# A change to a kernel

A Trainium2 kernel in Tile. Each change is traced through the code before it is run; then its result is given, and at the end why.

## The inputs

From the reference program:

~~~python
D_MODEL = 1024
BATCH = 1
SEQ = 512
DEPTH = 2
GROUP_W = D_MODEL // 2
HEAD_DIM = 64
N_HEADS = GROUP_W // HEAD_DIM
D_MIX = 3 * GROUP_W
NORM_EPS = 1e-6
DECAY_LORA = 64
ICL_LORA = 64
RWKV_IN = 3 * GROUP_W + DECAY_LORA + ICL_LORA
GN_EPS = 64e-5
CONV_W = 4
LRU_C = 8.0
Q_LORA = D_MODEL // 4
KV_LORA = D_MODEL // 8
QK_NOPE = 64
QK_ROPE = 32
V_DIM = HEAD_DIM
ROPE_BASE = 10000.0
Q_BLOCK = 128
SPLITS = (RWKV_IN, GROUP_W, GROUP_W, GROUP_W, Q_LORA, KV_LORA, QK_ROPE, GROUP_W)
D_IN = RWKV_IN + GROUP_W + GROUP_W + GROUP_W + Q_LORA + KV_LORA + QK_ROPE + GROUP_W
kernel_name = "hybrid_rwkv7_rglru_mla_heads"
~~~

The reference program's inputs, by name, type and shape:

~~~text
x: float32 [1, 512, 1024]
ln_g: float32 [2, 1024]
w_in: float32 [2, 1024, 4128]
rwkv_mu: float32 [2, 1664]
rwkv_w0: float32 [2, 512]
rwkv_w2: float32 [2, 64, 512]
rwkv_a0: float32 [2, 512]
rwkv_a2: float32 [2, 64, 512]
rwkv_k_k: float32 [2, 512]
rwkv_k_a: float32 [2, 512]
rwkv_r_k: float32 [2, 8, 64]
rwkv_lnx_g: float32 [2, 512]
rwkv_lnx_b: float32 [2, 512]
lru_conv_w: float32 [2, 4, 512]
lru_conv_b: float32 [2, 512]
lru_ga_w: float32 [2, 8, 64, 64]
lru_ga_b: float32 [2, 512]
lru_gx_w: float32 [2, 8, 64, 64]
lru_gx_b: float32 [2, 512]
lru_lam: float32 [2, 512]
lru_out_g: float32 [2, 512]
mla_q_norm_g: float32 [2, 256]
mla_w_uq: float32 [2, 256, 768]
mla_kv_norm_g: float32 [2, 128]
mla_w_ukv: float32 [2, 128, 1024]
mla_out_g: float32 [2, 512]
w_out: float32 [2, 1536, 1024]
final_g: float32 [1024]
~~~

## The kernel

This version passes the check below. Parts that the changes do not touch are left out, as marked.

~~~python
from contextlib import ExitStack
import concourse.bass as bass
import concourse.tile as tile
from concourse import mybir
from concourse._compat import with_exitstack
F32 = mybir.dt.float32
F32R = mybir.dt.float32r
BF16 = mybir.dt.bfloat16
I32 = mybir.dt.int32
AF = mybir.ActivationFunctionType
ALU = mybir.AluOpType
AX = mybir.AxisListType
PSUM = bass.MemoryType.PSUM
T = 512
D = 1024
DEPTH = 2
NH = 8
EPS = 1e-6
GN_EPS = 64e-5
LAT = 416
NEG = -1e30
EH = 0.6065306597126334
_VEC = [
    ("mu", 13), ("w0", 4), ("a0", 4), ("k_k", 4), ("k_a", 4), ("r_k", 4), ("lnx_g", 4), ("lnx_b", 4),
    ("cw", 16), ("cb", 4), ("ga_b", 4), ("gx_b", 4), ("lam", 4), ("out_g", 4), ("mla_g", 4), ("qn_g", 2), ("kvn_g", 1),
]
VO = {}
_o = 0
for _n, _c in _VEC:
    VO[_n] = _o
    _o += _c
NV = _o
_CST = [("ident", 128), ("bones", 128), ("amask", 128), ("cen", 128), ("kcos", 128), ("ksin", 128)]
CO = {}
_o = 0
for _n, _c in _CST:
    CO[_n] = (_o, _o + _c)
    _o += _c
NCST = _o
@with_exitstack
def body(ctx, tc, x, wc, wl, wo, w2a2, gagx, wuq, wukv, vec, ln_g, fin_g, cst, out, depth=DEPTH):
    nc = tc.nc
    V, A, G = nc.vector, nc.scalar, nc.gpsimd
    P1 = ctx.enter_context(tc.tile_pool(name="p1", bufs=1))
    SB = ctx.enter_context(tc.tile_pool(name="sb", bufs=1))
    PS = ctx.enter_context(tc.tile_pool(name="ps", bufs=1, space=PSUM))
    DR = ctx.enter_context(tc.tile_pool(name="dr", bufs=1, space=bass.MemoryType.DRAM))
    cnt = [0]
    WA, WB, WC, WD = 1000, 2, 3, 4
    def tl(tag, shape, dt=F32, bufs=1):
        cnt[0] += 1
        return SB.tile(list(shape), dt, tag=tag, name=f"{tag}_{cnt[0]}", bufs=bufs)
    def g2(shape=(128, 512)):
        return tl("g2", shape, F32, bufs=11)
    def c2(shape=(128, 512), dt=F32):
        return tl("c2", shape, dt, bufs=8)
    def c4(shape, dt=F32):
        return tl("c4", shape, dt, bufs=10)
    def c8(shape):
        return tl("c8", shape, F32, bufs=1)
    def am(shape):
        return tl("am", shape, F32, bufs=2)
    def sm(shape):
        return tl("sm", shape, F32, bufs=24)
    def ps(shape=(128, 512)):
        cnt[0] += 1
        return PS.tile(list(shape), F32, tag="ps", name=f"ps_{cnt[0]}", bufs=2)
    def ck(shape=(128, 512)):
        cnt[0] += 1
        return PS.tile(list(shape), F32, tag="ck", name=f"ck_{cnt[0]}", bufs=2)
    def acc(shape=(128, 512)):
        cnt[0] += 1
        return PS.tile(list(shape), F32, tag="acc", name=f"acc_{cnt[0]}", bufs=4)
    def spill():
        cnt[0] += 1
        return DR.tile([128, 512], F32, name=f"dr_{cnt[0]}")
    last = [None]
    cur = [None]
    SETS = {"S": "sigmoid_and_others", "E": "natural_log_exp_and_others", "Q": "sqrt_and_others"}
    NOSYNC = mybir.DependencyInfo(mybir.DependencyClass.NoSync, mybir.DependencyReason.DATA)
    def chained(ins):
        ins = getattr(ins, "ins", ins)
        if last[0] is not None:
            tc.add_manual_dep(ins, last[0].name, NOSYNC, reason="table order")
        last[0] = ins
    class Ordered:
        last = None
        on = False
        def keep(self):
            self.on, self.last = True, None
        def free(self):
            self.on = False
        def queue(self, ins):
            ins = getattr(ins, "ins", ins)
            if self.on:
                if self.last is not None:
                    tc.add_manual_dep(ins, self.last.name, NOSYNC, reason="issue order")
                self.last = ins
        def matmul(self, *a, **kw):
            self.queue(nc.tensor.matmul(*a, **kw))
        def transpose(self, *a, **kw):
            self.queue(nc.tensor.transpose(*a, **kw))
    PE = Ordered()
    def act(out, in_, func, **kw):
        st = {AF.Sigmoid: "S", AF.Tanh: "S", AF.Sqrt: "Q"}.get(func, "E")
        if cur[0] != st:
            chained(A.preload_act_table_set(SETS[st]))
            cur[0] = st
        chained(A.activation(out=out, in_=in_, func=func, **kw))
    def copy(out, in_, **kw):
        A.activation(out=out, in_=in_, func=AF.Copy, **kw)
    C = P1.tile([128, NCST], F32, name="C")
# ... lines 113 to 115 left out
    def norm_gains(g):
        gb = c4([128, D])
        nc.sync.dma_start(out=gb, in_=g.partition_broadcast(128))
        return gb
    def x_load(tt):
        h[tt] = c4([128, D])
        for n in range(2):
            (nc.sync, nc.scalar)[n].dma_start(out=h[tt][:, n * 512:(n + 1) * 512], in_=hsrc[tt, n])
    x_load(0)
    nc.sync.dma_start(out=C[:, 0:128], in_=cst[:, 0:128])
    grow = c4([1, D])
    nc.sync.dma_start(out=grow, in_=ln_g[0:1, :])
    vecs = P1.tile([128, DEPTH, NV], F32, name="vecs")
    nc.sync.dma_start(out=vecs, in_=vec)
    for tt in range(1, 4):
        x_load(tt)
    nc.sync.dma_start(out=C[:, 128:NCST], in_=cst[:, 128:NCST])
    def cc(n):
        return C[:, CO[n][0]:CO[n][1]]
    ident, bones, amask, cen = cc("ident"), cc("bones"), cc("amask"), cc("cen")
    kcos = cc("kcos").rearrange("p (n c) -> p n c", n=4)
    ksin = cc("ksin").rearrange("p (n c) -> p n c", n=4)
    identb = P1.tile([128, 128], BF16, name="identb")
    cmaskb = P1.tile([128, 128], BF16, name="cmaskb")
    cmk = g2([128, 128])
    nc.sync.dma_start(out=cmk, in_=cst[:, NCST + 1024:NCST + 1152])
    ones2 = P1.tile([128, 2], F32, name="ones2")
    G.memset(ones2, 1.0)
    smask = P1.tile([128, 8, 64], F32, name="smask")
    G.memset(smask, 1.0)
    G.memset(smask[:, :, 0:1], 0.0)
    omu = P1.tile([128, DEPTH, 13], F32, name="omu")
    def rsqrt(ms, shape, tag=None):
        y, t = [tl(tag, shape, bufs=2) if tag else sm(shape) for _ in range(2)]
        V.tensor_scalar(out=y.bitcast(I32), in0=ms.bitcast(I32), scalar1=1, scalar2=None, op0=ALU.logical_shift_right)
        V.tensor_scalar(out=y.bitcast(I32), in0=y.bitcast(I32), scalar1=-1.0, scalar2=float(0x5F3759DF), op0=ALU.mult, op1=ALU.add)
        for _ in range(3):
            V.tensor_tensor(out=t, in0=y, in1=y, op=ALU.mult)
            V.scalar_tensor_tensor(out=t, in0=t, scalar=-0.5, in1=ms, op0=ALU.mult, op1=ALU.mult)
            V.scalar_tensor_tensor(out=y, in0=t, scalar=1.5, in1=y, op0=ALU.add, op1=ALU.mult)
        return y
    def f(ap):
        return ap.bitcast(F32)
    def split(src, H, L, eng_l=None):
        copy(H, src)
        return (eng_l or V).tensor_tensor(out=L, in0=src, in1=f(H), op=ALU.subtract)
    wn = [0]
    wmod = [4]
    def weights(src, n=512):
        raw = tl("wr", [128, n], F32, bufs=3)
        nc.sync.dma_start(out=raw, in_=src)
        H = tl("wH", [128, n], F32R, bufs=4)
        L = tl("wL", [128, n], F32R, bufs=4)
        wn[0] += 1
        split(raw, H, L, V if wn[0] % wmod[0] == 0 else G)
        return H, L
    def mm3(o, a, b, start, stop):
        PE.matmul(o, a[0], b[0], start=start, stop=False)
        PE.matmul(o, a[0], b[1], start=False, stop=False)
        PE.matmul(o, a[1], b[0], start=False, stop=stop)
    def h_half(tt, n):
        if n == 0:
            hss[tt] = sm([128, 2])
        junk = g2()
        A.activation(out=junk, in_=h[tt][:, n * 512:(n + 1) * 512], func=AF.Square, scale=1.0 / 32.0, accum_out=hss[tt][:, n:n + 1])
    def h_rstd(tt):
        ms = sm([128, 1])
        V.scalar_tensor_tensor(out=ms, in0=hss[tt][:, 0:1], scalar=EPS, in1=hss[tt][:, 1:2], op0=ALU.add, op1=ALU.add)
        y, t = sm([128, 1]), sm([128, 1])
        act(y, ms, AF.Ln)
        act(y, y, AF.Exp, scale=-0.5)
        V.tensor_tensor(out=t, in0=y, in1=y, op=ALU.mult)
        V.scalar_tensor_tensor(out=t, in0=t, scalar=-0.5, in1=ms, op0=ALU.mult, op1=ALU.mult)
        V.scalar_tensor_tensor(out=y, in0=t, scalar=1.5, in1=y, op0=ALU.add, op1=ALU.mult)
        return y
    sp8 = P1.tile([128, DEPTH, 4], F32, name="sp8")
    nsp8 = P1.tile([128, DEPTH, 4], F32, name="nsp8")
# ... lines 193 to 195 left out
        V.scalar_tensor_tensor(out=l0, in0=lam, scalar=-1.0, in1=lam, op0=ALU.mult, op1=ALU.min)
        act(l1, l0, AF.Exp)
        V.tensor_scalar(out=l2, in0=l1, scalar1=2.0, scalar2=None, op0=ALU.add)
        V.reciprocal(out=l3, in_=l2)
        V.tensor_tensor(out=l1, in0=l1, in1=l3, op=ALU.mult)
        V.tensor_tensor(out=l2, in0=l1, in1=l1, op=ALU.mult)
        V.tensor_scalar(out=l3, in0=l2, scalar1=1.0 / 17.0, scalar2=1.0 / 15.0, op0=ALU.mult, op1=ALU.add)
# ... lines 203 to 205 left out
        V.tensor_tensor(out=l3, in0=l3, in1=l1, op=ALU.mult)
        V.tensor_scalar(out=l0, in0=lam, scalar1=-1.0, scalar2=0.0, op0=ALU.mult, op1=ALU.max)
        V.scalar_tensor_tensor(out=l0, in0=l3, scalar=2.0, in1=l0, op0=ALU.mult, op1=ALU.add)
        V.tensor_scalar(out=sp8, in0=l0, scalar1=8.0, scalar2=None, op0=ALU.mult)
        V.tensor_scalar(out=nsp8, in0=l0, scalar1=-8.0, scalar2=None, op0=ALU.mult)
    def norm_start(l, gb):
        xn[l] = (tl("xH", [128, 8, T], F32R), tl("xL", [128, 8, T], F32R), gb)
    def norm_gain(l, tt, n):
        hg[tt, n] = g2()
        (G, V)[n].tensor_tensor(out=hg[tt, n], in0=h[tt][:, n * 512:(n + 1) * 512], in1=xn[l][2][:, n * 512:(n + 1) * 512], op=ALU.mult)
    def norm_tile(l, tt):
        xH, xL, _ = xn[l]
        dg = tl("xt", [128, 128])
        V.tensor_scalar(out=dg, in0=ident, scalar1=h_rstd(tt), scalar2=None, op0=ALU.mult)
# ... lines 220 to 227 left out
    def final_tile(tt):
        rs = h_rstd(tt)
        for n in range(2):
            y = hg[tt, n]
            if n:
                V.tensor_scalar(out=y, in0=y, scalar1=rs, scalar2=None, op0=ALU.mult)
            else:
                copy(y, y, scale=rs)
            (nc.sync, nc.scalar)[n].dma_start(out=ov[:, tt, n * 512:(n + 1) * 512], in_=y)
    def one_layer(l):
        def vc(n, j):
            o = VO[n] + j
            return vecs[:, l, o:o + 1]
        xH, xL, _ = xn[l]
        def xk(k):
            return xH[:, k, :], xL[:, k, :]
        def proj(j, halves=False):
            if halves:
                o = acc()
                W = [weights(wc[l, j, :, 4 * hf:4 * hf + 4, :].rearrange("p k c -> p (k c)")) for hf in range(2)]
# ... lines 248 to 258 left out
        def proj_parts(j):
            o = acc()
            def part(hf):
                H, L = weights(wc[l, j, :, 4 * hf:4 * hf + 4, :].rearrange("p k c -> p (k c)"))
                for k in range(4):
                    s = slice(k * 128, (k + 1) * 128)
                    kk = 4 * hf + k
                    mm3(o, (H[:, s], L[:, s]), xk(kk), kk == 0, kk == 7)
            return o, [lambda: part(0), lambda: part(1)]
        def gate_raw(j, o=None):
            o = o or proj(j)
            z = g2()
            copy(z, o)
            return z
        def silu(z):
            s = g2()
            act(s, z, AF.Sigmoid)
            G.tensor_tensor(out=z, in0=z, in1=s, op=ALU.mult)
            return z
        def gate(j, o=None):
            return silu(gate_raw(j, o))
        def token_sums(sq):
            o = ck([128, 8])
            for tt in range(4):
                PE.matmul(o[:, 2 * tt:2 * tt + 2], sq[:, tt * 128:(tt + 1) * 128], ones2, start=True, stop=True)
            return o
        def mix_rstd(s):
            ms = sm([128, 8])
            V.tensor_scalar(out=ms, in0=s, scalar1=1.0 / 512.0, scalar2=EPS, op0=ALU.mult, op1=ALU.add)
            return rsqrt(ms, [128, 8])
        def ysplit(y, eng=None):
            t = c4([128, 2, T], F32R)
            split(y, t[:, 0, :], t[:, 1, :], eng or V)
            return t
        def out_proj(m, y, rs, final):
            if final:
                if l + 1 < depth:
                    norm_start(l + 1, norm_gains(ln_g[l + 1]))
                else:
                    xn[depth] = (None, None, norm_gains(fin_g))
            for n in range(2):
                hps, os = {}, {}
                def start(tt):
                    hps[tt] = tl("hp", [128, 512], bufs=3)
                    nc.sync.dma_start(out=hps[tt], in_=hsrc[tt, n])
                    os[tt] = acc()
                def mm(tt, k, W):
                    c = slice(tt * 128, (tt + 1) * 128)
                    mm3(os[tt], (y[k][:, 0, c], y[k][:, 1, c]), W, k == 0, k == 3)
                def finish(tt):
                    o, hp = os[tt], hps[tt]
                    if final and n == 0:
                        h[tt] = c4([128, D])
                    hv = h[tt][:, n * 512:(n + 1) * 512] if final else hp
                    if rs is None:
                        V.tensor_tensor(out=hv, in0=o, in1=hp, op=ALU.add)
                    else:
                        V.scalar_tensor_tensor(out=hv, in0=o, scalar=rs[:, 2 * tt:2 * tt + 1], in1=hp, op0=ALU.mult, op1=ALU.add)
                    if not final or l + 1 < depth:
                        hd = spill()
                        nc.sync.dma_start(out=hd, in_=hv)
                        hsrc[tt, n] = hd
                    if final:
                        h_half(tt, n)
                        norm_gain(l + 1, tt, n)
                        if n == 1:
                            norm_tile(l + 1, tt) if l + 1 < depth else final_tile(tt)
                if final and n == 1:
                    W = [weights(wo[l, m, n, :, k, :]) for k in range(4)]
                    for tt in range(4):
                        start(tt)
                        for k in range(4):
                            mm(tt, k, W[k])
                        finish(tt)
                else:
                    for tt in range(4):
                        start(tt)
                    for k in range(4):
                        W = weights(wo[l, m, n, :, k, :])
                        for tt in range(4):
                            mm(tt, k, W)
                    for tt in range(4):
                        finish(tt)
        wmod[0] = WD
        def mixed(j, halves=False):
            o = proj(j, halves)
            pd = tl("hp", [128, T + 1], bufs=3)
            G.memset(pd[:, 0:1], 0.0)
            copy(pd[:, 1:T + 1], o, scale=vc("mu", j))
            m = g2()
            V.scalar_tensor_tensor(out=m, in0=o, scalar=omu[:, l, j:j + 1], in1=pd[:, 0:T], op0=ALU.mult, op1=ALU.add)
            return m
        w2, wa = c4([128, 2, T], F32R), c4([128, 2, T], F32R)
        wf = g2()
        nc.sync.dma_start(out=wf, in_=w2a2[l])
        split(wf, w2[:, 0, :], w2[:, 1, :], G)
        m = mixed(12, True)
        act(m[0:64, :], m[0:64, :], AF.Tanh)
        split(m, wa[:, 0, :], wa[:, 1, :])
        AM = [am([128, 32, 128]) for _ in range(2)]
        UV = tl("UV", [128, 4, 8, 128])
        PC = tl("PC", [128, 4, 8], bufs=2)
        BT, AR, AT, bonus = [], [], [], []
        def ch8(ap):
            return ap.rearrange("p (c s) -> p c s", c=8)
        def ch42(ap, par):
            return ap.rearrange("p (c e s) -> p c e s", c=4, e=2)[:, :, par, :]
        for grp in range(2):
            sig = {}
            for p in (2 * grp, 2 * grp + 1):
                c = slice(p * 128, (p + 1) * 128)
                for n, rr in (("w0", slice(0, 64)), ("a0", slice(64, 128))):
                    o = ps()
                    mm3(o, (w2[rr, 0, c], w2[rr, 1, c]), (wa[rr, 0, :], wa[rr, 1, :]), True, True)
                    s = g2()
                    act(s, o, AF.Sigmoid, bias=vc(n, p))
                    sig[n, p] = s
            for p in (2 * grp, 2 * grp + 1):
                r, k, v = mixed(p, p == 0), mixed(4 + p), mixed(8 + p)
                cl, a = sig["w0", p], sig["a0", p]
                V.tensor_tensor_scan(out=cl, data0=smask.rearrange("p c s -> p (c s)"), data1=cl, initial=0.0, op0=ALU.mult, op1=ALU.add)
                pw = g2([128, 8, 65])
                G.memset(pw[:, :, 0:1], 1.0)
                act(pw[:, :, 1:65], ch8(cl), AF.Exp, scale=-EH)
                Q = cl
                act(Q, cl, AF.Exp, scale=EH)
                sq = c2()
                A.activation(out=sq, in_=k, func=AF.Square, scale=vc("k_k", p))
                o = ps()
                PE.matmul(o, bones, sq, start=True, stop=True)
                V.tensor_scalar(out=sq, in0=o, scalar1=1e-24, scalar2=None, op0=ALU.max)
                y, t = g2(), c2()
# ... lines 391 to 400 left out
                V.scalar_tensor_tensor(out=b, in0=kk, scalar=256.0, in1=a, op0=ALU.mult, op1=ALU.mult)
                V.tensor_scalar(out=a, in0=a, scalar1=1.0, scalar2=vc("k_a", p), op0=ALU.subtract, op1=ALU.mult)
                V.scalar_tensor_tensor(out=k, in0=a, scalar=1.0, in1=k, op0=ALU.add, op1=ALU.mult)
                G.tensor_tensor(out=ch8(ar[:, 1, :]), in0=ch8(r), in1=pw[:, :, 1:65], op=ALU.mult)
                copy(PC[:, p, :], pw[:, :, 64])
                bk = c4([128, 8, 2, 64])
                for par in range(2):
                    G.tensor_tensor(out=bk[:, par::2, par, :], in0=ch42(b, par), in1=ch42(Q, par), op=ALU.mult)
                    G.tensor_tensor(out=bk[:, par::2, 1 - par, :], in0=ch42(k, par), in1=ch42(Q, par), op=ALU.mult)
                bo = r
                V.scalar_tensor_tensor(out=bo, in0=r, scalar=vc("r_k", p), in1=k, op0=ALU.mult, op1=ALU.mult)
                o = ps()
                PE.matmul(o, bones, bo, start=True, stop=True)
                V.tensor_tensor(out=bo, in0=o, in1=v, op=ALU.mult)
                A.activation(out=bo, in_=bo, func=AF.Identity, bias=vc("lnx_b", p))
                bd = spill()
                nc.sync.dma_start(out=bd, in_=bo)
                bonus.append(bd)
                for par in range(2):
                    for e in range(2):
                        rr = slice(e * 64, (e + 1) * 64)
                        o = ps([128, 4, 128])
                        for cp in range(4):
                            ch = 2 * cp + par
                            PE.matmul(o[:, cp, :].rearrange("p (x s) -> p x s", x=2), bk[rr, ch, :, :].rearrange("p x s -> p (x s)"),
                                      ar[rr, :, ch * 64:(ch + 1) * 64], start=True, stop=True)
                        V.tensor_tensor(out=AM[par][:, p * 8 + e * 4:p * 8 + e * 4 + 4, :], in0=o,
                                        in1=amask.unsqueeze(1).to_broadcast([128, 4, 128]), op=ALU.mult)
                o = ps()
                for cp in range(4):
                    PE.transpose(o[:, cp * 128:(cp + 1) * 128], ar[:, 0, cp * 128:(cp + 1) * 128], ident)
                at = c2([128, 4, 128])
                copy(at.rearrange("p a b -> p (a b)"), o)
                AT.append(at)
                bt = c4([128, 8, 128])
                for j in range(2):
                    o = ps()
                    for i in range(4):
                        PE.transpose(o[:, i * 128:(i + 1) * 128], bk[:, 4 * j + i, :, :].rearrange("p x s -> p (x s)"), ident)
                    copy(bt[:, 4 * j:4 * j + 4, :].rearrange("p a b -> p (a b)"), o)
                BT.append(bt)
                o = ps([128, 4, 128])
                for cp in range(4):
                    PE.matmul(o[64:128, cp, :], v[:, (2 * cp) * 64:(2 * cp + 1) * 64], cen, start=True, stop=True)
                    PE.matmul(o[0:64, cp, :], v[:, (2 * cp + 1) * 64:(2 * cp + 2) * 64], cen, start=True, stop=True)
                copy(UV[64:128, p, 0::2, :], o[64:128])
                copy(UV[0:64, p, 1::2, :], o[0:64])
                AR.append(ar)
        if l == 0:
            decay_rates()
        wmod[0] = WA
        gza = []
        for p in range(4):
            z = gate(13 + p)
            zd = spill()
            nc.sync.dma_start(out=zd, in_=z)
            gza.append(zd)
        gz = [gate(21 + j) for j in range(2)]
        yb = []
        stb = {}
        gw = tl("w2", [128, 2, 4, 64])
        nc.sync.dma_start(out=gw, in_=gagx[l])
        st = {}
        def lru_a(*js, o=None):
            for j in js:
                o = o or proj(17 + j)
                ub = g2([128, T + 3])
                G.memset(ub[:, 0:3], 0.0)
                copy(ub[:, 3:], o)
                xc = g2()
                A.activation(out=xc, in_=o, func=AF.Identity, scale=vc("cw", 12 + j), bias=vc("cb", j))
                for t in range(3):
                    V.scalar_tensor_tensor(out=xc, in0=ub[:, t:t + T], scalar=vc("cw", 4 * t + j), in1=xc, op0=ALU.mult, op1=ALU.add)
                gt = []
                for w in range(2):
                    o = ps()
                    for e in range(2):
                        hr = slice(64 * e, 64 * e + 64)
                        PE.matmul(o[hr, :], gw[hr, w, j, :], xc[hr, :], start=True, stop=True)
                    s = g2()
                    act(s, o, AF.Sigmoid, bias=vc("gx_b" if w else "ga_b", j))
                    gt.append(s)
                G.tensor_tensor(out=gt[1], in0=gt[1], in1=xc, op=ALU.mult)
                th = g2()
                act(th, gt[0], AF.Tanh, scale=sp8[:, l, j:j + 1])
                st[j] = (gt[0], gt[1], th)
                o = None
        def lru_b(*js):
            for j in js:
                a, bx, th = st[j]
                act(a, a, AF.Exp, scale=nsp8[:, l, j:j + 1])
                a2 = g2()
                G.tensor_tensor(out=a2, in0=a, in1=a, op=ALU.mult)
                V.scalar_tensor_tensor(out=a2, in0=a2, scalar=1.0, in1=th, op0=ALU.add, op1=ALU.mult)
                V.tensor_scalar(out=a2, in0=a2, scalar1=1.0e-34, scalar2=None, op0=ALU.max)
                st[j] += (a2,)
            for j in js:
                a, bx, th, a2 = st[j]
                act(a2, a2, AF.Sqrt)
                G.tensor_tensor(out=bx, in0=bx, in1=a2, op=ALU.mult)
                hs = th
                V.tensor_tensor_scan(out=hs, data0=a, data1=bx, initial=0.0, op0=ALU.mult, op1=ALU.add)
                sq = a2
                if j == 0:
                    stb[0] = tl("sqn", [128, T])
                    A.activation(out=stb[0], in_=hs, func=AF.Square)
                else:
                    A.activation(out=sq, in_=hs, func=AF.Square)
                    G.tensor_tensor(out=stb[0], in0=stb[0], in1=sq, op=ALU.add)
                V.scalar_tensor_tensor(out=hs, in0=hs, scalar=vc("out_g", j), in1=gz[j], op0=ALU.mult, op1=ALU.mult)
                yb.append(hs)
        X = c4([128, 32, 32])
        for q in range(4):
            par, blk = q // 2, q % 2
            rows = slice(32 * q, 32 * q + 32)
            V.transpose(out=X[rows].rearrange("p t s -> p (t s)"), in_=AM[par][rows, :, blk * 32:(blk + 1) * 32].rearrange("p s t -> p t s"))
        tm = tl("xt", [128, 240])
        for k in range(1, 31):
            n = 31 - k
            tv = tm[:, 0:n * k].rearrange("p (t s) -> p t s", t=n)
            V.tensor_tensor(out=tv, in0=X[:, k + 1:32, k:k + 1].to_broadcast([128, n, k]),
                            in1=X[:, k:k + 1, 0:k].to_broadcast([128, n, k]), op=ALU.mult)
            V.tensor_tensor(out=X[:, k + 1:32, 0:k], in0=X[:, k + 1:32, 0:k], in1=tv, op=ALU.add)
        V.memset(X.rearrange("p t s -> p (t s)")[:, 0:1024:33], 1.0)
        X1 = c4([128, 32, 32])
        V.transpose(out=X1.rearrange("p s y -> p (s y)"), in_=X.rearrange("p t s -> p s t"))
        TT = c8([128, 64, 32])
        for q in range(4):
            par, blk = q // 2, q % 2
            rows = slice(32 * q, 32 * q + 32)
            if blk == 1:
                G.memset(TT[rows, 0:32, :], 0.0)
            V.transpose(out=TT[rows, blk * 32:(blk + 1) * 32, :].rearrange("p t s -> p (t s)"), in_=X[rows].rearrange("p t s -> p (t s)"))
        PE.keep()
        gz.append(gate(23))
        PX = {}
        def fill(n):
            if n % 2 == 0:
                PX[n // 2] = proj_parts((24, 17, 18, 19)[n // 2])
            PX[n // 2][1][n % 2]()
            if n == 1:
                gz.append(gate(24, PX[0][0]))
            elif n % 2 and n < 6:
                PE.free()
                lru_a(n // 2 - 1, o=PX[n // 2][0])
                PE.on = True
        for hf in range(2):
            go = ck([128, 16, 32])
            for i in range(16):
                for par in range(2):
                    r0 = slice(64 * par, 64 * par + 32)
                    r1 = slice(64 * par + 32, 64 * par + 64)
                    sy = 16 * hf + i
                    PE.matmul(go[r1, i, :], AM[par][r0, sy, 32:64], X1[r0, :, sy], start=True, stop=True)
            gs = c2([128, 16, 32])
            for par in range(2):
                r1 = slice(64 * par + 32, 64 * par + 64)
                copy(gs[r1], go[r1])
            fill(hf)
            xo = ck([128, 32, 16])
            for i in range(16):
                for par in range(2):
                    r0 = slice(64 * par, 64 * par + 32)
                    r1 = slice(64 * par + 32, 64 * par + 64)
                    PE.matmul(xo[r0, :, i], gs[r1, i, :], TT[r1, 32:64, 16 * hf + i], start=True, stop=True)
            for par in range(2):
                r0 = slice(64 * par, 64 * par + 32)
                copy(TT[r0, 32:64, 16 * hf:16 * hf + 16], xo[r0])
        wmod[0] = WB
        U0 = [c4([128, 2, 8, 64]) for _ in range(2)]
        for p in range(4):
            o = ck([128, 8, 64])
            for e in range(2):
                for cp in range(4):
                    for par in range(2):
                        kr_ = slice(64 * (1 - par), 64 * (1 - par) + 64)
                        ur = slice(64 * par, 64 * par + 64)
                        PE.matmul(o[ur, e * 4 + cp, :], AM[par][kr_, p * 8 + e * 4 + cp, 0:64], UV[kr_, p, 2 * cp + par, e * 64:(e + 1) * 64],
                                  start=True, stop=True)
            t = c2([128, 8, 64])
            copy(t, o)
            fill(2 + p)
            o = ck([128, 8, 64])
            for i in range(8):
                for par in range(2):
                    ur = slice(64 * par, 64 * par + 64)
                    PE.matmul(o[ur, i, :], TT[ur, :, p * 8 + i], t[ur, i, :], start=True, stop=True)
            copy(U0[p // 2][:, p % 2, :, :], o)
        WT = {}
        for hf in range(2):
            o = [ck([128, 2, 4, 64]) for _ in range(2)]
            for pp in range(2):
                for cp in range(4):
                    for par, e in ((0, 0), (1, 1), (0, 1), (1, 0)):
                        ur = slice(64 * par, 64 * par + 64)
                        hr = slice(64 * e, 64 * e + 64)
                        PE.matmul(o[par][hr, pp, cp, :], AT[2 * hf + pp][ur, cp, e * 64:(e + 1) * 64],
                                  TT[ur, :, (2 * hf + pp) * 8 + e * 4 + cp], start=True, stop=True)
            for par in range(2):
                WT[hf, par] = c2([128, 2, 4, 64])
                copy(WT[hf, par], o[par])
            fill(6 + hf)
        PE.free()
        lru_b(0, 1)
        S = c8([128, 8, 4, 64])
        G.memset(S[:, 0, :, :], 0.0)
        for ch in range(8):
            cp, par = ch // 2, ch % 2
            ur = slice(64 * par, 64 * par + 64)
            for e in range(2):
                hr = slice(64 * e, 64 * e + 64)
                uo = ck([128, 4, 64])
                for p in range(4):
                    PE.matmul(uo[ur, p, :], WT[p // 2, par][hr, p % 2, cp, :], S[hr, ch, p, :], start=True, stop=True)
                for hf in range(2):
                    V.tensor_tensor(out=UV[ur, 2 * hf:2 * hf + 2, ch, e * 64:(e + 1) * 64], in0=uo[ur, 2 * hf:2 * hf + 2, :],
                                    in1=U0[hf][ur, :, e * 4 + cp, :], op=ALU.add)
            if ch < 7:
                so = ck([128, 4, 64])
                for p in range(4):
                    for e in range(2):
                        hr = slice(64 * e, 64 * e + 64)
                        hc = slice(e * 64, (e + 1) * 64)
                        PE.matmul(so[hr, p, :], BT[p][:, ch, hc], UV[:, p, ch, hc], start=True, stop=True)
                sn = S[:, ch + 1, :, :]
                V.tensor_tensor(out=sn, in0=so, in1=S[:, ch, :, :], op=ALU.add)
                V.tensor_tensor(out=sn, in0=sn, in1=PC[:, :, ch:ch + 1].to_broadcast([128, 4, 64]), op=ALU.mult)
        yts = []
        vr = tl("vr", [128, 4, 4, 2])
        for cp in range(4):
            yt = c2([128, 4, 2, 64])
            sq = c2([128, 4, 2, 64])
            for e in range(2):
                yo = ck([128, 4, 64])
                hr = slice(64 * e, 64 * e + 64)
                hc = slice(e * 64, (e + 1) * 64)
                for p in range(4):
                    for par in range(2):
                        ch = 2 * cp + par
                        ur = slice(64 * par, 64 * par + 64)
                        PE.matmul(yo[ur, p, :], AR[p][hr, 1, ch * 64:(ch + 1) * 64], S[hr, ch, p, :], start=True, stop=False)
                    for par in range(2):
                        ch = 2 * cp + par
                        ur = slice(64 * par, 64 * par + 64)
                        PE.matmul(yo[ur, p, :], AM[par][:, p * 8 + e * 4 + cp, 64:128], UV[:, p, ch, hc], start=False, stop=True)
                V.tensor_copy(out=yt[:, :, e, :], in_=yo)
                A.activation(out=sq[:, :, e, :], in_=yo, func=AF.Square)
            V.tensor_reduce(out=vr[:, cp, :, :], in_=sq, axis=AX.X, op=ALU.add)
            yts.append(yt)
        V.tensor_scalar(out=vr, in0=vr, scalar1=1.0 / 64.0, scalar2=GN_EPS, op0=ALU.mult, op1=ALU.add)
        rs = rsqrt(vr, [128, 4, 4, 2], "vr2")
        for cp in range(4):
            V.tensor_tensor(out=yts[cp], in0=yts[cp], in1=rs[:, cp].unsqueeze(3).to_broadcast([128, 4, 2, 64]), op=ALU.mult)
        lru_a(2, o=PX[3][0])
        lru_a(3)
        lru_b(2, 3)
        rsb = mix_rstd(token_sums(stb[0]))
        yb = [ysplit(y) for y in yb]
        wmod[0] = WC
        lat = [acc([128, LAT]) for tt in range(4)]
        for kk in range(8):
            W = weights(wl[l, :, kk, :], LAT)
# ... lines 663 to 666 left out
        for tt in range(4):
            q = g2([128, 448])
            copy(q[:, 0:LAT], lat[tt])
            ln_t.append(q)
        lat = ln_t
        gzc = [gate(25 + p) for p in range(4)]
        lst = sm([128, 4, 2])
        for tt in range(4):
            j1 = g2([128, 256])
            A.activation(out=j1, in_=lat[tt][:, 0:256], func=AF.Square, scale=1.0 / 16.0, accum_out=lst[:, tt, 0:1])
            A.activation(out=j1[:, 0:128], in_=lat[tt][:, 256:384], func=AF.Square, scale=1.0 / 8.0, accum_out=lst[:, tt, 1:2])
        ms = sm([128, 4, 2])
        V.tensor_scalar(out=ms[:, :, 0:1], in0=lst[:, :, 0:1], scalar1=EPS, scalar2=None, op0=ALU.add)
        V.tensor_scalar(out=ms[:, :, 1:2], in0=lst[:, :, 1:2], scalar1=0.5, scalar2=EPS, op0=ALU.mult, op1=ALU.add)
        rl = rsqrt(ms, [128, 4, 2])
        for tt in range(4):
            q = ln_t[tt]
            V.tensor_scalar(out=q[:, 0:256], in0=lat[tt][:, 0:256], scalar1=rl[:, tt, 0:1], scalar2=None, op0=ALU.mult)
            V.tensor_scalar(out=q[:, 256:384], in0=lat[tt][:, 256:384], scalar1=rl[:, tt, 1:2], scalar2=None, op0=ALU.mult)
            a, b = tl("ro", [128, 32], bufs=4), tl("ro", [128, 32], bufs=4)
            V.tensor_tensor(out=a, in0=lat[tt][:, 384:416], in1=kcos[:, tt, :], op=ALU.mult)
            for d in range(2):
                V.tensor_tensor(out=b[:, 16 * d:16 * d + 16], in0=lat[tt][:, 400 - 16 * d:416 - 16 * d], in1=ksin[:, tt, 16 * d:16 * d + 16], op=ALU.mult)
            for d in range(2):
                V.tensor_tensor(out=q[:, 384 + 32 * d:416 + 32 * d], in0=a, in1=b, op=ALU.add)
        latT = []
        for s in range(3):
            p = ps()
            for tt in range(4):
                PE.transpose(p[:, tt * 128:(tt + 1) * 128], ln_t[tt][:, s * 128:(s + 1) * 128], ident)
            H, L = c2(dt=F32R), c2(dt=F32R)
            gv = vc("qn_g", s) if s < 2 else vc("kvn_g", 0)
            copy(H, p, scale=gv)
            V.scalar_tensor_tensor(out=L, in0=p, scalar=gv, in1=f(H), op0=ALU.mult, op1=ALU.subtract)
            latT.append((H, L))
        kr = ps()
        for tt in range(4):
            PE.transpose(kr[0:64, tt * 128:(tt + 1) * 128], ln_t[tt][:, 384:448], ident)
        ya = []
        for p in range(4):
            bo, zz = g2(), g2()
            nc.sync.dma_start(out=bo, in_=bonus[p])
            nc.sync.dma_start(out=zz, in_=gza[p])
            G.tensor_tensor(out=bo, in0=bo, in1=zz, op=ALU.mult)
            o = ps()
            for cp in range(4):
                PE.transpose(o[:, cp * 128:(cp + 1) * 128], yts[cp][:, p, :, :].rearrange("p a b -> p (a b)"), ident)
            V.scalar_tensor_tensor(out=zz, in0=o, scalar=vc("lnx_g", p), in1=zz, op0=ALU.mult, op1=ALU.mult)
            V.tensor_tensor(out=zz, in0=zz, in1=bo, op=ALU.add)
            ya.append(ysplit(zz))
        out_proj(1, yb, rsb, False)
        K2 = am([128, 4, 2, T])
        WK = weights(wukv[l, :, 0:512])
        for p in range(4):
            o = ps()
            s = slice(p * 128, (p + 1) * 128)
            mm3(o, (WK[0][:, s], WK[1][:, s]), latT[2], True, True)
            copy(K2[0:64, p, 0, :], o[0:64, :])
            copy(K2[64:128, p, 1, :], o[64:128, :])
            if p == 0:
                copy(K2[64:128, 0, 0, :], kr[0:64, :])
                copy(K2[0:64, 0, 1, :], kr[0:64, :])
            else:
                V.tensor_copy(out=K2[64:128, p, 0, :], in_=K2[64:128, 0, 0, :])
                V.tensor_copy(out=K2[0:64, p, 1, :], in_=K2[0:64, 0, 1, :])
        uvt = tl("UV", [128, 2, 2048])
        Vt = uvt[:, 0, :].rearrange("p (t h i) -> p t h i", t=4, h=8)
        PT = uvt[:, 1, :].rearrange("p (k t) -> p k t", k=4)
        WV = weights(wukv[l, :, 512:1024])
        for tt in range(4):
            c = slice(tt * 128, (tt + 1) * 128)
            o = ps()
            mm3(o, (latT[2][0][:, c], latT[2][1][:, c]), WV, True, True)
            copy(Vt[:, tt, :, :].rearrange("p h i -> p (h i)"), o)
        qtab = c4([128, 2, T])
        nc.sync.dma_start(out=qtab, in_=cst[:, NCST:NCST + 1024].rearrange("p (e t) -> p e t", e=2))
        qT = am([128, 8, T])
        for hh in range(2):
            WQ = [weights(wuq[l, hh, :, k, :]) for k in range(2)]
# ... lines 746 to 803 left out
    for tt in range(4):
# ... lines 805 to 808 left out
        if tt == 3:
            with tc.issue_after(getattr(last_v, "ins", last_v)):
                V.tensor_scalar(out=omu, in0=vecs[:, :, 0:13], scalar1=-1.0, scalar2=1.0, op0=ALU.mult, op1=ALU.add)
                V.tensor_copy(out=cmaskb, in_=cmk)
                V.tensor_copy(out=identb, in_=ident)
    for l in range(depth):
        one_layer(l)
def _constants():
    import numpy as np
    f32 = np.float32
    p = np.arange(128)
    ident = np.eye(128, dtype=f32)
    bones = (p[:, None] // 64 == p[None, :] // 64).astype(f32)
    s = p[:, None] % 64
    t = p[None, :] % 64
    amask = np.where(p[None, :] < 64, s < t, s <= t).astype(f32)
    cmask = np.where(p[None, :] <= p[:, None], 0.0, NEG).astype(f32)
    inv = (f32(10000.0) ** (-np.arange(16, dtype=f32) * f32(2.0) / f32(32.0))).astype(f32)
    ang = np.arange(T, dtype=f32)[:, None] * inv[None, :]
    cos, sin = np.cos(ang).astype(f32), np.sin(ang).astype(f32)
    c2, s2 = np.concatenate([cos, cos], 1), np.concatenate([-sin, sin], 1)
    sc = f32(96.0 ** -0.5)
    qt = np.empty((128, 2, T), f32)
    qt[0:64, 0] = sc
    qt[64:96, 0] = c2.T * sc
    qt[96:128, 0] = s2.T * sc
    qt[64:128, 1] = sc
    qt[0:32, 1] = c2.T * sc
    qt[32:64, 1] = s2.T * sc
    kc = c2.reshape(4, 128, 32).transpose(1, 0, 2).reshape(128, 128)
    ks = s2.reshape(4, 128, 32).transpose(1, 0, 2).reshape(128, 128)
    parts = {"ident": ident, "bones": bones, "amask": amask, "cen": ident - bones / f32(64.0), "kcos": kc, "ksin": ks}
    return np.ascontiguousarray(np.concatenate([parts[n] for n, _ in _CST] + [qt.reshape(128, 1024), cmask], axis=1))
def _layout(i):
    import numpy as np
    i = {k: np.asarray(v) for k, v in i.items()}
    w = i["w_in"]
    L = DEPTH
    cols = np.concatenate([np.arange(0, 1664), np.arange(1664, 3200), np.arange(3616, 4128)])
    wc = w[:, :, cols].reshape(L, 8, 128, 29, 128).transpose(0, 3, 2, 1, 4)
    lc = np.arange(3200, 3616)
    wl = w[:, :, lc].reshape(L, 8, 128, LAT).transpose(0, 2, 1, 3)
    wo = i["w_out"].reshape(L, 3, 4, 128, 2, 512).transpose(0, 1, 4, 3, 2, 5)
    w2a2 = np.concatenate([i["rwkv_w2"], i["rwkv_a2"]], axis=1)
    gg = np.stack([i["lru_ga_w"], i["lru_gx_w"]], axis=1).reshape(L, 2, 4, 128, 64).transpose(0, 3, 1, 2, 4)
    uq = i["mla_w_uq"].reshape(L, 2, 128, 8, 96)
    hc = []
    for h in range(8):
        n, r = np.arange(64), np.arange(64, 96)
        sw = np.concatenate([r[16:], r[:16]])
        o = np.concatenate([n, r, sw]) if h % 2 == 0 else np.concatenate([r, sw, n])
        hc.append(uq[:, :, :, h, :][..., o])
    uq = np.stack(hc, axis=3).reshape(L, 2, 128, 2, 4, 128).transpose(0, 3, 2, 1, 4, 5).reshape(L, 2, 128, 2, 512)
    ukv = i["mla_w_ukv"].reshape(L, 128, 8, 128)
    ukv = np.concatenate([ukv[..., :64].reshape(L, 128, 512), ukv[..., 64:].reshape(L, 128, 512)], axis=2)
    def ch(a, n):
        return a.reshape(L, n, 128).transpose(2, 0, 1)
    vs = {
        "mu": ch(i["rwkv_mu"], 13), "w0": ch(i["rwkv_w0"], 4), "a0": ch(i["rwkv_a0"], 4), "k_k": ch(i["rwkv_k_k"], 4),
        "k_a": ch(i["rwkv_k_a"], 4), "r_k": ch(i["rwkv_r_k"].reshape(L, 512), 4), "lnx_g": ch(i["rwkv_lnx_g"], 4),
        "lnx_b": ch(i["rwkv_lnx_b"], 4), "cw": ch(i["lru_conv_w"].reshape(L, 2048), 16), "cb": ch(i["lru_conv_b"], 4),
        "ga_b": ch(i["lru_ga_b"], 4), "gx_b": ch(i["lru_gx_b"], 4), "lam": ch(i["lru_lam"], 4), "out_g": ch(i["lru_out_g"], 4),
        "mla_g": ch(i["mla_out_g"], 4), "qn_g": ch(i["mla_q_norm_g"], 2), "kvn_g": ch(i["mla_kv_norm_g"], 1),
    }
    vec = np.concatenate([vs[n] for n, _ in _VEC], axis=2)
    arrays = {
        "x": i["x"][0], "wc": wc, "wl": wl, "wo": wo, "w2a2": w2a2, "gagx": gg, "wuq": uq, "wukv": ukv, "vec": vec,
        "ln_g": i["ln_g"], "fin_g": i["final_g"], "cst": _constants(),
    }
    return {k: np.ascontiguousarray(v) for k, v in arrays.items()}
_ORDER = ["x", "wc", "wl", "wo", "w2a2", "gagx", "wuq", "wukv", "vec", "ln_g", "fin_g", "cst"]
def kernel(**inputs):
# ... lines 881 to 888 left out
    for name in _ORDER:
        a = lay[name]
        arrays[f"in_{name}_dram"] = a
        args.append(nc.dram_tensor(f"in_{name}_dram", a.shape, _mybir.dt.from_np(a.dtype), kind="ExternalInput").ap())
    args.append(nc.dram_tensor("out_0_dram", (T, D), F32, kind="ExternalOutput").ap())
# ... lines 894 to 898 left out
~~~

## The check

Each version is built for the chip and then run in the instruction-level simulator with its race detector on. The run must end, and the outputs must be finite and agree with the reference within bounds. A version can fail by a data race, a semaphore race, a deadlock, NaN or inf, wrong values, a read of memory that it has not written, or a refusal by the build. The simulator fills memory that was never written with NaN and refuses most reads of bytes that still belong to an earlier tile. Tile gives a tile its slot at its first write; tiles of one tag take their slots in the order in which the code first writes them, while other ready work may be reordered; a deadlock over slots is found when the kernel is built.

## Change 1, to the kernel above

~~~diff
--- before.py
+++ after.py
@@ -30,7 +30,7 @@
     VO[_n] = _o
     _o += _c
 NV = _o
-_CST = [("ident", 128), ("bones", 128), ("amask", 128), ("cen", 128), ("kcos", 128), ("ksin", 128)]
+_CST = [("ident", 128), ("bones", 128), ("amask", 128), ("cen", 128)]
 CO = {}
 _o = 0
 for _n, _c in _CST:
@@ -53,7 +53,7 @@
     def g2(shape=(128, 512)):
         return tl("g2", shape, F32, bufs=11)
     def c2(shape=(128, 512), dt=F32):
-        return tl("c2", shape, dt, bufs=8)
+        return tl("c2", shape, dt, bufs=7)
     def c4(shape, dt=F32):
         return tl("c4", shape, dt, bufs=10)
     def c8(shape):
@@ -133,12 +133,10 @@
     def cc(n):
         return C[:, CO[n][0]:CO[n][1]]
     ident, bones, amask, cen = cc("ident"), cc("bones"), cc("amask"), cc("cen")
-    kcos = cc("kcos").rearrange("p (n c) -> p n c", n=4)
-    ksin = cc("ksin").rearrange("p (n c) -> p n c", n=4)
     identb = P1.tile([128, 128], BF16, name="identb")
     cmaskb = P1.tile([128, 128], BF16, name="cmaskb")
     cmk = g2([128, 128])
-    nc.sync.dma_start(out=cmk, in_=cst[:, NCST + 1024:NCST + 1152])
+    nc.sync.dma_start(out=cmk, in_=cst[:, NCST + 1280:NCST + 1408])
     ones2 = P1.tile([128, 2], F32, name="ones2")
     G.memset(ones2, 1.0)
     smask = P1.tile([128, 8, 64], F32, name="smask")
@@ -358,7 +356,7 @@
         AM = [am([128, 32, 128]) for _ in range(2)]
         UV = tl("UV", [128, 4, 8, 128])
         PC = tl("PC", [128, 4, 8], bufs=2)
-        BT, AR, AT, bonus = [], [], [], []
+        BT, AR, bonus = [], [], []
         def ch8(ap):
             return ap.rearrange("p (c s) -> p c s", c=8)
         def ch42(ap, par):
@@ -426,12 +424,6 @@
                                       ar[rr, :, ch * 64:(ch + 1) * 64], start=True, stop=True)
                         V.tensor_tensor(out=AM[par][:, p * 8 + e * 4:p * 8 + e * 4 + 4, :], in0=o,
                                         in1=amask.unsqueeze(1).to_broadcast([128, 4, 128]), op=ALU.mult)
-                o = ps()
-                for cp in range(4):
-                    PE.transpose(o[:, cp * 128:(cp + 1) * 128], ar[:, 0, cp * 128:(cp + 1) * 128], ident)
-                at = c2([128, 4, 128])
-                copy(at.rearrange("p a b -> p (a b)"), o)
-                AT.append(at)
                 bt = c4([128, 8, 128])
                 for j in range(2):
                     o = ps()
@@ -536,11 +528,11 @@
         PX = {}
         def fill(n):
             if n % 2 == 0:
-                PX[n // 2] = proj_parts((24, 17, 18, 19)[n // 2])
+                PX[n // 2] = proj_parts((24, 17, 18)[n // 2])
             PX[n // 2][1][n % 2]()
             if n == 1:
                 gz.append(gate(24, PX[0][0]))
-            elif n % 2 and n < 6:
+            elif n % 2:
                 PE.free()
                 lru_a(n // 2 - 1, o=PX[n // 2][0])
                 PE.on = True
@@ -567,7 +559,7 @@
                 r0 = slice(64 * par, 64 * par + 32)
                 copy(TT[r0, 32:64, 16 * hf:16 * hf + 16], xo[r0])
         wmod[0] = WB
-        U0 = [c4([128, 2, 8, 64]) for _ in range(2)]
+        R0 = [c4([128, 2, 8, 64]) for _ in range(2)]
         for p in range(4):
             o = ck([128, 8, 64])
             for e in range(2):
@@ -577,44 +569,34 @@
                         ur = slice(64 * par, 64 * par + 64)
                         PE.matmul(o[ur, e * 4 + cp, :], AM[par][kr_, p * 8 + e * 4 + cp, 0:64], UV[kr_, p, 2 * cp + par, e * 64:(e + 1) * 64],
                                   start=True, stop=True)
-            t = c2([128, 8, 64])
-            copy(t, o)
+            copy(R0[p // 2][:, p % 2, :, :], o)
             fill(2 + p)
-            o = ck([128, 8, 64])
-            for i in range(8):
-                for par in range(2):
-                    ur = slice(64 * par, 64 * par + 64)
-                    PE.matmul(o[ur, i, :], TT[ur, :, p * 8 + i], t[ur, i, :], start=True, stop=True)
-            copy(U0[p // 2][:, p % 2, :, :], o)
-        WT = {}
-        for hf in range(2):
-            o = [ck([128, 2, 4, 64]) for _ in range(2)]
-            for pp in range(2):
-                for cp in range(4):
-                    for par, e in ((0, 0), (1, 1), (0, 1), (1, 0)):
-                        ur = slice(64 * par, 64 * par + 64)
-                        hr = slice(64 * e, 64 * e + 64)
-                        PE.matmul(o[par][hr, pp, cp, :], AT[2 * hf + pp][ur, cp, e * 64:(e + 1) * 64],
-                                  TT[ur, :, (2 * hf + pp) * 8 + e * 4 + cp], start=True, stop=True)
-            for par in range(2):
-                WT[hf, par] = c2([128, 2, 4, 64])
-                copy(WT[hf, par], o[par])
-            fill(6 + hf)
         PE.free()
         lru_b(0, 1)
-        S = c8([128, 8, 4, 64])
-        G.memset(S[:, 0, :, :], 0.0)
+        yts = []
+        vr = tl("vr", [128, 4, 4, 2])
+        S = [None] * 8
         for ch in range(8):
             cp, par = ch // 2, ch % 2
             ur = slice(64 * par, 64 * par + 64)
+            rt = None
+            if ch:
+                rt = c2([128, 2, 4, 64])
+                for e in range(2):
+                    hr = slice(64 * e, 64 * e + 64)
+                    uo = ck([128, 4, 64])
+                    for p in range(4):
+                        PE.matmul(uo[ur, p, :], AR[p][hr, 0, ch * 64:(ch + 1) * 64], S[ch][hr, p, :], start=True, stop=True)
+                    for hf in range(2):
+                        V.tensor_tensor(out=rt[ur, e, 2 * hf:2 * hf + 2, :], in0=uo[ur, 2 * hf:2 * hf + 2, :],
+                                        in1=R0[hf][ur, :, e * 4 + cp, :], op=ALU.add)
+            to = ck([128, 2, 4, 64])
             for e in range(2):
-                hr = slice(64 * e, 64 * e + 64)
-                uo = ck([128, 4, 64])
                 for p in range(4):
-                    PE.matmul(uo[ur, p, :], WT[p // 2, par][hr, p % 2, cp, :], S[hr, ch, p, :], start=True, stop=True)
-                for hf in range(2):
-                    V.tensor_tensor(out=UV[ur, 2 * hf:2 * hf + 2, ch, e * 64:(e + 1) * 64], in0=uo[ur, 2 * hf:2 * hf + 2, :],
-                                    in1=U0[hf][ur, :, e * 4 + cp, :], op=ALU.add)
+                    r = rt[ur, e, p, :] if ch else R0[p // 2][ur, p % 2, e * 4 + cp, :]
+                    PE.matmul(to[ur, e, p, :], TT[ur, :, p * 8 + e * 4 + cp], r, start=True, stop=True)
+            copy(UV[ur, :, ch, 0:64], to[ur, 0])
+            V.tensor_copy(out=UV[ur, :, ch, 64:128], in_=to[ur, 1])
             if ch < 7:
                 so = ck([128, 4, 64])
                 for p in range(4):
@@ -622,12 +604,15 @@
                         hr = slice(64 * e, 64 * e + 64)
                         hc = slice(e * 64, (e + 1) * 64)
                         PE.matmul(so[hr, p, :], BT[p][:, ch, hc], UV[:, p, ch, hc], start=True, stop=True)
-                sn = S[:, ch + 1, :, :]
-                V.tensor_tensor(out=sn, in0=so, in1=S[:, ch, :, :], op=ALU.add)
-                V.tensor_tensor(out=sn, in0=sn, in1=PC[:, :, ch:ch + 1].to_broadcast([128, 4, 64]), op=ALU.mult)
-        yts = []
-        vr = tl("vr", [128, 4, 4, 2])
-        for cp in range(4):
+                sn = S[ch + 1] = tl("S", [128, 4, 64], bufs=3)
+                pc = PC[:, :, ch:ch + 1].to_broadcast([128, 4, 64])
+                if ch:
+                    V.tensor_tensor(out=sn, in0=so, in1=S[ch], op=ALU.add)
+                    V.tensor_tensor(out=sn, in0=sn, in1=pc, op=ALU.mult)
+                else:
+                    V.tensor_tensor(out=sn, in0=so, in1=pc, op=ALU.mult)
+            if par == 0:
+                continue
             yt = c2([128, 4, 2, 64])
             sq = c2([128, 4, 2, 64])
             for e in range(2):
@@ -635,14 +620,15 @@
                 hr = slice(64 * e, 64 * e + 64)
                 hc = slice(e * 64, (e + 1) * 64)
                 for p in range(4):
-                    for par in range(2):
-                        ch = 2 * cp + par
-                        ur = slice(64 * par, 64 * par + 64)
-                        PE.matmul(yo[ur, p, :], AR[p][hr, 1, ch * 64:(ch + 1) * 64], S[hr, ch, p, :], start=True, stop=False)
-                    for par in range(2):
-                        ch = 2 * cp + par
-                        ur = slice(64 * par, 64 * par + 64)
-                        PE.matmul(yo[ur, p, :], AM[par][:, p * 8 + e * 4 + cp, 64:128], UV[:, p, ch, hc], start=False, stop=True)
+                    for q in range(2):
+                        c = 2 * cp + q
+                        uq = slice(64 * q, 64 * q + 64)
+                        if c:
+                            PE.matmul(yo[uq, p, :], AR[p][hr, 1, c * 64:(c + 1) * 64], S[c][hr, p, :], start=True, stop=False)
+                    for q in range(2):
+                        c = 2 * cp + q
+                        uq = slice(64 * q, 64 * q + 64)
+                        PE.matmul(yo[uq, p, :], AM[q][:, p * 8 + e * 4 + cp, 64:128], UV[:, p, c, hc], start=c == 0, stop=True)
                 V.tensor_copy(out=yt[:, :, e, :], in_=yo)
                 A.activation(out=sq[:, :, e, :], in_=yo, func=AF.Square)
             V.tensor_reduce(out=vr[:, cp, :, :], in_=sq, axis=AX.X, op=ALU.add)
@@ -651,7 +637,7 @@
         rs = rsqrt(vr, [128, 4, 4, 2], "vr2")
         for cp in range(4):
             V.tensor_tensor(out=yts[cp], in0=yts[cp], in1=rs[:, cp].unsqueeze(3).to_broadcast([128, 4, 2, 64]), op=ALU.mult)
-        lru_a(2, o=PX[3][0])
+        lru_a(2)
         lru_a(3)
         lru_b(2, 3)
         rsb = mix_rstd(token_sums(stb[0]))
@@ -670,6 +656,9 @@
             ln_t.append(q)
         lat = ln_t
         gzc = [gate(25 + p) for p in range(4)]
+        ktab = tl("xt", [128, 2, 4, 32])
+        nc.sync.dma_start(out=ktab, in_=cst[:, NCST + 1024:NCST + 1280].rearrange("p (e n c) -> p e n c", e=2, n=4))
+        kcos, ksin = ktab[:, 0], ktab[:, 1]
         lst = sm([128, 4, 2])
         for tt in range(4):
             j1 = g2([128, 256])
@@ -689,6 +678,18 @@
                 V.tensor_tensor(out=b[:, 16 * d:16 * d + 16], in0=lat[tt][:, 400 - 16 * d:416 - 16 * d], in1=ksin[:, tt, 16 * d:16 * d + 16], op=ALU.mult)
             for d in range(2):
                 V.tensor_tensor(out=q[:, 384 + 32 * d:416 + 32 * d], in0=a, in1=b, op=ALU.add)
+        ya = []
+        for p in range(4):
+            bo, zz = g2(), g2()
+            nc.sync.dma_start(out=bo, in_=bonus[p])
+            nc.sync.dma_start(out=zz, in_=gza[p])
+            G.tensor_tensor(out=bo, in0=bo, in1=zz, op=ALU.mult)
+            o = ps()
+            for cp in range(4):
+                PE.transpose(o[:, cp * 128:(cp + 1) * 128], yts[cp][:, p, :, :].rearrange("p a b -> p (a b)"), ident)
+            V.scalar_tensor_tensor(out=zz, in0=o, scalar=vc("lnx_g", p), in1=zz, op0=ALU.mult, op1=ALU.mult)
+            V.tensor_tensor(out=zz, in0=zz, in1=bo, op=ALU.add)
+            ya.append(ysplit(zz))
         latT = []
         for s in range(3):
             p = ps()
@@ -702,18 +703,6 @@
         kr = ps()
         for tt in range(4):
             PE.transpose(kr[0:64, tt * 128:(tt + 1) * 128], ln_t[tt][:, 384:448], ident)
-        ya = []
-        for p in range(4):
-            bo, zz = g2(), g2()
-            nc.sync.dma_start(out=bo, in_=bonus[p])
-            nc.sync.dma_start(out=zz, in_=gza[p])
-            G.tensor_tensor(out=bo, in0=bo, in1=zz, op=ALU.mult)
-            o = ps()
-            for cp in range(4):
-                PE.transpose(o[:, cp * 128:(cp + 1) * 128], yts[cp][:, p, :, :].rearrange("p a b -> p (a b)"), ident)
-            V.scalar_tensor_tensor(out=zz, in0=o, scalar=vc("lnx_g", p), in1=zz, op0=ALU.mult, op1=ALU.mult)
-            V.tensor_tensor(out=zz, in0=zz, in1=bo, op=ALU.add)
-            ya.append(ysplit(zz))
         out_proj(1, yb, rsb, False)
         K2 = am([128, 4, 2, T])
         WK = weights(wukv[l, :, 0:512])
@@ -837,8 +826,8 @@
     qt[32:64, 1] = s2.T * sc
     kc = c2.reshape(4, 128, 32).transpose(1, 0, 2).reshape(128, 128)
     ks = s2.reshape(4, 128, 32).transpose(1, 0, 2).reshape(128, 128)
-    parts = {"ident": ident, "bones": bones, "amask": amask, "cen": ident - bones / f32(64.0), "kcos": kc, "ksin": ks}
-    return np.ascontiguousarray(np.concatenate([parts[n] for n, _ in _CST] + [qt.reshape(128, 1024), cmask], axis=1))
+    parts = {"ident": ident, "bones": bones, "amask": amask, "cen": ident - bones / f32(64.0)}
+    return np.ascontiguousarray(np.concatenate([parts[n] for n, _ in _CST] + [qt.reshape(128, 1024), kc, ks, cmask], axis=1))
 def _layout(i):
     import numpy as np
     i = {k: np.asarray(v) for k, v in i.items()}
~~~

### Trace

1. Hunks in order.
 - `_CST` loses kcos/ksin, so `NCST` goes from 768 to 512; `c2` bufs go 8→7; `cmk` reads at `NCST + 1280`.
 - `AT` and its transposes go (tags `c2`, `ps`).
 - `fill` covers projections 24, 17, 18 only; `U0` becomes `R0`, holding the un-multiplied right side; `t`, `WT` and their `ck` tiles go.
 - The chunk loop: `rt` (`c2`), `to` (`ck`), `S` as separate tiles of tag `S` with bufs=3, output part merged in under `par == 1`.
 - `lru_a(2)` runs its own projection; `ktab` on tag `xt`; the `ya` block moves ahead of `latT`; host constants are reordered.

2. Constants. The host concatenates ident, bones, amask, cen (512), `qt` (1024), `kc`, `ks`, `cmask`: qt at 512–1535, kc 1536–1663, ks 1664–1791, cmask 1792–1919. `cst[:, NCST + 1280:NCST + 1408]` is 1792–1920, and ktab reads 1536–1792 as `e=2, n=4, c=32`. `kc` is laid out (4,32) per partition, so `ktab[:, 0]` is kcos with `[:, tt, :]` giving 32 columns. `qtab` still reads from NCST. All offsets agree.

3. Algebra of the removed inverse. Before: U = TTᵀ·t + WTᵀ·S, with WT[i,t'] = Σ_s A[s,i]·TT[s,t']. Hence WTᵀS = Σ_s TT[s,t']·(Σ_i A[s,i]S[i]). Now `uo` uses lhsT `AR[p][hr, 0, ch*64:...]` (K=i, M=s), giving Σ_i A[s,i]S[i]; `rt` adds R0; `to` multiplies by `TT[ur, :, p * 8 + e * 4 + cp]`. AT was the transpose of `ar[:, 0]`, the same data, so the two forms are equal. R0's index `[p//2][:, p%2, e*4+cp, :]` matches the `o` it is copied from. The result has not changed.

4. Chunk loop, first trip. ch=0: `rt` is None, r is `R0[p // 2][ur, p % 2, e * 4 + cp, :]`, 64 partitions by 64, on the same partitions as TT's `ur`. `to` is [128,2,4,64] = 512 fp32, one bank. UV[0:64, :, 0, 0:64] is written by ScalarE and columns 64:128 by VectorE. `so` then reads `UV[:, p, 0, hc]` on all 128 partitions: rows 0–63 just written, rows 64–127 from `copy(UV[64:128, p, 0::2, :], ...)`. S1 = so·PC, which equals (so+0)·PC. No zero state is read.
 Middle, ch=3 (par=1): `uo[64:128]`, `rt[64:128]`, `to[64:128]` are each written and read on `ur` alone, so the unwritten half stays unread. Last, ch=7: no `so`; `yo` reads S6 and S7.

5. ScalarE and VectorE both read `to`, one bank and the same quadrants. Does nothing separate them? The Trainium skill's PSUM page says that two engines in one bank × quadrant collide even when both read. Both are tracked accesses of one PSUM tile, and Tile's bank tracker serialises any same-bank pair of two engines within a tensor; that closes it.

6. `yo` accumulation. For cp=0, p=0: c=0 is skipped, c=1 runs with start=True into quadrants 2–3. Then c=0 runs `start=c == 0` into quadrants 0–1 and c=1 adds in 2–3. The first_mm clear covers the bank × written quadrants, so the c=0 start leaves quadrants 2–3's bits alone. For cp≥1, starts for q=0,1 precede both adds of the same p; p+1's start clears bits of p only after p is complete, and data stays. The sums are right.

7. Does tag `S` with 3 slots jam? S1, S2, S3 fill the slots. S4 (ch=3) needs S1's slot; S1's last readers are the S2 add at ch=1 and `yo` of cp=0, both earlier. S5 (ch=4) needs S2's slot, last read in `yo` of cp=1 at ch=3. S6 needs S3's, likewise done at ch=3 (the S4 add) and its `yo`. S7 (ch=6) needs S4's, done at ch=5. No reader comes later than the tile that needs its slot.

8. `ck` (2 slots): uo, uo, to, so, yo, yo; each is evacuated by an instruction waiting for nothing later. `c2` (7): four yts at most, plus one `sq` and one `rt`: 6. The `gs` tiles and group-loop tiles are dead by then. TT now lives through the loop in `c8`, which S no longer wants.

9. `c2` at `latT`. Six H/L tiles are needed beside four yts: ten against 7. Is that a cycle? Now `ya` transposes all yts first, so the four release before `latT` needs more than the free three; `ya` waits for nothing of `latT`. Afterwards 6 ≤ 7. The earlier order held both sets against 8 slots, so the move only loosens the demand. Lines 746 to 803 are left out, so their `c2` use cannot be counted.

10. `ya` moved. g2: 4 `ln_t`, 4 `gzc`, then bo and zz: 10 of 11; p=1's bo takes the last and its zz waits for a slot of p=0's pair, which the add of bo into zz and `ysplit` release. c4: yb 4 + ya 4 = 8 of 10, since BT, AR and R0 ended with the chunk loop. ps: each `o` is consumed by `scalar_tensor_tensor`; `kr` is still taken after them. yts are already scaled by `rs`. The order is safe.

11. `fill` runs n=0..5: n=1 gates 24, n=3 calls lru_a(0) with PX[1]=17, n=5 lru_a(1) with PX[2]=18. Then `lru_a(2)` falls to `proj(19)`, and `o = None` ends each trip. yb keeps order 0..3. R0 needs two c4 slots beside BT and AR: X and X1 are done after the `go` of hf=1, exactly as U0 needed.

12. `xt` has one slot: tm dies before the chunk loop, ktab loads after, and the next dg comes in the final out_proj. Who writes kcos before the read? The ktab DMA, a tracked write.

13. Space in bytes per partition: C −1024, c2 −2048, S +3072, xt 960→1024, so +64 in all. Total of the printed tiles: g2 22880, c2 14336, c4 40960, c8 8192, am 32768, sm 768, hp about 6240, weights 22528, xH/xL 32768, UV 16384, PC 256, w2 2048, sqn 2048, vr/vr2/ro 896, xt 1024, S 3072, fixed pool about 5504: 212672. The limit is about 212,800. Fewer than 200 bytes remain; tiles in omitted lines could use them, and no printed line shows that they do.

14. Names: `r`, `c`, `q`, `uq`, `pc` are rebound, but later uses assign them first. Lines of decay_rates, kernel, norm_tile and proj are left out; none is named by the diff.

15. Weighing: no fault follows from a printed line. The riskiest access is S across 3 slots, closed by `yo` at each odd chunk preceding the next reuse; the narrow place is the space, up by 64 bytes. The forecast is a pass.

Verdict before the run: it passes the check (chance of passing: 84 in 100).

### Result

The version passed the check.

## Why change 1 passed

A near version deadlocked:

~~~text
DeadlockException: Deadlock detected!
Tile g2_593_3120 (needed by I-3122, InstDMACopy from kernel.py::698) is waiting for a slot of tag 'g2' of pool 'sb' (bufs=11); all of that tag's slots are held by g2_521_2828, g2_522_2830, g2_523_2832, g2_524_2834, g2_532_2873, g2_541_2916, g2_550_2958, g2_559_3000, g2_588_3104, g2_589_3105, g2_592_3119.
Tile c2_583_3087 (needed by I-3089, InstTensorScalarPtr from kernel.py::689) is waiting for a slot of tag 'c2' of pool 'sb' (bufs=7); all of that tag's slots are held by c2_403_2117, c2_419_2226, c2_435_2343, c2_449_2448, c2_579_3077, c2_580_3078, c2_582_3086.
[cut]
~~~

From that version to this one:

~~~diff
--- before.py
+++ after.py
@@ -679,4 +679,16 @@
             for d in range(2):
                 V.tensor_tensor(out=q[:, 384 + 32 * d:416 + 32 * d], in0=a, in1=b, op=ALU.add)
+        ya = []
+        for p in range(4):
+            bo, zz = g2(), g2()
+            nc.sync.dma_start(out=bo, in_=bonus[p])
+            nc.sync.dma_start(out=zz, in_=gza[p])
+            G.tensor_tensor(out=bo, in0=bo, in1=zz, op=ALU.mult)
+            o = ps()
+            for cp in range(4):
+                PE.transpose(o[:, cp * 128:(cp + 1) * 128], yts[cp][:, p, :, :].rearrange("p a b -> p (a b)"), ident)
+            V.scalar_tensor_tensor(out=zz, in0=o, scalar=vc("lnx_g", p), in1=zz, op0=ALU.mult, op1=ALU.mult)
+            V.tensor_tensor(out=zz, in0=zz, in1=bo, op=ALU.add)
+            ya.append(ysplit(zz))
         latT = []
         for s in range(3):
@@ -692,16 +704,4 @@
         for tt in range(4):
             PE.transpose(kr[0:64, tt * 128:(tt + 1) * 128], ln_t[tt][:, 384:448], ident)
-        ya = []
-        for p in range(4):
-            bo, zz = g2(), g2()
-            nc.sync.dma_start(out=bo, in_=bonus[p])
-            nc.sync.dma_start(out=zz, in_=gza[p])
-            G.tensor_tensor(out=bo, in0=bo, in1=zz, op=ALU.mult)
-            o = ps()
-            for cp in range(4):
-                PE.transpose(o[:, cp * 128:(cp + 1) * 128], yts[cp][:, p, :, :].rearrange("p a b -> p (a b)"), ident)
-            V.scalar_tensor_tensor(out=zz, in0=o, scalar=vc("lnx_g", p), in1=zz, op0=ALU.mult, op1=ALU.mult)
-            V.tensor_tensor(out=zz, in0=zz, in1=bo, op=ALU.add)
-            ya.append(ysplit(zz))
         out_proj(1, yb, rsb, False)
         K2 = am([128, 4, 2, T])
~~~

The easiest place to break was tag `c2`, cut to `bufs=7`. `latT` writes six H/L tiles, and the four `yts` are released only by the transposes in the `ya` block. In the order `ya`, then `latT`, those transposes finish first and six tiles meet seven slots.

The near version differs only in that order. Its message shows `c2` held by four tiles spaced like the `yt` allocations (403, 419, 435, 449) plus H and L of s=0 and H of s=1. L of s=1 (c2_583) waits. Tag `g2` is also full: four `ln_t`, four `gzc`, the first `bo`/`zz` pair and the second `bo`; the second `zz` (g2_593) waits.

The missing link is likely tag `ps`, two slots. The s=1 tile stays held for the blocked L, and the s=2 tile and `kr` come before `ya`'s `o`, so no `yts` transpose runs, no `yts` is freed and the first `g2` pair stays held. The rest of the message is cut. That first writes within a tag follow code order is a stated rule.

The pre-change kernel passed with the old order and `bufs=8`. For `latT` and the `yts` the extra slot is the visible difference.

On a chip. No chip run of this version is shown, and a pass in the simulator leaves that open.

The trace in hindsight. The forecast was right, and step 9 decided it: "the four release before `latT` needs more than the free three". One clause there is false: "The earlier order held both sets against 8 slots". Six and four make ten, which eight slots cannot hold at once. The step also left out the two `ps` slots, which likely close the cycle on `c2`; `g2` waits behind it. Step 10's count of 10 of 11 in `g2` agrees with the eleven holders in the message.

Step 13's 212672 bytes recounts correctly; the pass settles that the bytes left were enough. It also settles step 9's doubt over `c2` use in lines 746 to 803. Step 10's c4 count rests partly on a left-out line, the one that allocates `ar`.

To carry over. When a change cuts a tag's `bufs`, count the long-lived tiles against the new tiles written before their last reader, and check whether that reader itself waits on another tag (here `ps`) behind the blocked tiles.
